# A change to a kernel

A Trainium2 kernel in Tile for eight cores. Each change is traced through the code before it is run; then its result is given, and at the end why.

## The inputs

From the reference program:

~~~python
D_MODEL = 2048
BATCH = 1
SEQ = 256
DEPTH = 1
GRID_W = 64
CTX_LEN = 256
N_HEADS_ATTN = 16
HEAD_DIM = 64
D_ATTN = N_HEADS_ATTN * HEAD_DIM
D_MIX = D_MODEL
D_CONV = D_MIX - D_ATTN
N_CONV_GROUPS = 16
CONV_WIDTH = 3
WIN_H = 8
WIN_W = 16
ROW_BLOCK = 2
D_FF = 5632
ROPE_BASE = 10000.0
EPS = 1e-6
N_MOD = 9
SPLITS = (D_ATTN, 2 * D_ATTN, 3 * D_ATTN, 3 * D_ATTN + D_CONV, 3 * D_ATTN + 2 * D_CONV)
D_IN = 3 * D_ATTN + 3 * D_CONV
kernel_name = "hybrid_na_shortconv_macaron_dit_layer"
_drawn_inputs = setup_float32
def setup_float32(seed: int = 0) -> dict:
    key = jax.random.key(0)
    ks = jax.random.split(key, 24)
    f32 = jnp.float32
    L, D = DEPTH, D_MODEL
    def nrm(k, shape, s):
        return jax.random.normal(k, shape, f32) * s
    def gain(k, shape):
        return 1.0 + 0.05 * jax.random.normal(k, shape, f32)
    return {
        "x": nrm(ks[0], (BATCH, SEQ, D), 1.0),
        "c": nrm(ks[1], (BATCH, D), 1.0),
        "ctx": nrm(ks[2], (BATCH, CTX_LEN, D), 1.0),
        "c_ctx": nrm(ks[3], (D,), 1.0),
        "w_ada": nrm(ks[4], (L, D, N_MOD * D), 0.5 * D ** -0.5),
        "b_ada": nrm(ks[5], (L, N_MOD * D), 0.02),
        "ff1_norm": gain(ks[6], (L, D)),
        "ff1_w_in": nrm(ks[7], (L, D, 2 * D_FF), D ** -0.5),
        "ff1_w_out": nrm(ks[8], (L, D_FF, D), D_FF ** -0.5),
        "mix_norm": gain(ks[9], (L, D)),
        "w_in": nrm(ks[10], (L, D, D_IN), D ** -0.5),
        "q_norm": gain(ks[11], (L, HEAD_DIM)),
        "k_norm": gain(ks[12], (L, HEAD_DIM)),
        "rpb": nrm(ks[13], (L, N_HEADS_ATTN, 2 * WIN_H - 1, 2 * WIN_W - 1), 0.1),
        "conv_w": nrm(ks[14], (L, CONV_WIDTH, D_CONV), CONV_WIDTH ** -0.5),
        "conv_b": nrm(ks[15], (L, D_CONV), 0.02),
        "out_norm_attn": gain(ks[16], (L, D_ATTN)),
        "out_norm_conv": gain(ks[17], (L, D_CONV)),
        "w_out": nrm(ks[18], (L, D_MIX, D), D_MIX ** -0.5),
        "ff2_norm": gain(ks[19], (L, D)),
        "ff2_w_in": nrm(ks[20], (L, D, 2 * D_FF), D ** -0.5),
        "ff2_w_out": nrm(ks[21], (L, D_FF, D), D_FF ** -0.5),
    }
def setup_float32(seed=0):
    import zlib
    import numpy as np
    out = dict(_drawn_inputs(seed))
    spreads = {}
    factors = {'ff1_norm': 7.116,
     'mix_norm': 2.911,
     'q_norm': 8.0,
     'k_norm': 8.0,
     'rpb': 40.716,
     'conv_b': 64.0,
     'out_norm_attn': 25.79,
     'out_norm_conv': 25.75,
     'ff2_norm': 8.0}
    for name, (base, spread) in spreads.items():
        noise = np.random.default_rng([zlib.crc32(name.encode()), seed]).standard_normal(out[name].shape)
        drawn = base * np.exp(spread * noise) if base else spread * noise
        out[name] = __import__('jax').numpy.asarray(drawn.astype(out[name].dtype))
    for name, factor in factors.items():
        out[name] = (out[name] * factor).astype(out[name].dtype)
    return out
def setup_inputs():
    return {k: jnp.asarray(v).astype(jnp.bfloat16) for k, v in setup_float32(0).items()}
~~~

## The kernel

This version passes the check below. Parts that the changes do not touch are left out, as marked.

~~~python
import numpy as np
import ml_dtypes
import concourse.bass as bass
import concourse.tile as tile
from concourse import mybir
BF = mybir.dt.bfloat16
F32 = mybir.dt.float32
F16 = mybir.dt.float16
HS = 2.0 ** -6
ALU = mybir.AluOpType
ACT = mybir.ActivationFunctionType
AX = mybir.AxisListType
GROUPS = [list(range(8))]
D = 2048
EPS = 1e-6
_ALL = ("core_a", "core_b", "hbm")
def input_shard_spec():
    return {
        "ff1_norm": (None, _ALL),
        "mix_norm": (None, _ALL),
        "ff2_norm": (None, _ALL),
        "rpb": (None, _ALL, None, None),
        "conv_w": (None, None, _ALL),
        "conv_b": (None, _ALL),
        "out_norm_attn": (None, _ALL),
        "out_norm_conv": (None, _ALL),
        "ff1_w_out": (None, _ALL, None),
    }
def _tables():
# ... lines 30 to 35 left out
    rope = np.stack([np.tile(cs.T, (2, 1)), np.tile(sn.T, (2, 1))], 1).astype(np.float32)
# ... lines 37 to 41 left out
    mask = np.tile(m, (2, 4))[::-1]
# ... lines 43 to 49 left out
def kernel(tc, ins, outs):
# ... lines 51 to 55 left out
    SYNC = mybir.DependencyInfo(mybir.DependencyClass.Sync, mybir.DependencyReason.DATA)
    pid = nc.sync.partition_id()
    ET = mybir.EngineType
# ... lines 59 to 64 left out
    ):
        def T(shape, dt=F32, name=None, tag=None, pool=ap, **kw):
            return pool.tile(shape, dt, name=name, tag=tag or name, **kw)
        nbank = [0]
        rot = list(range(8))
        def PS(shape, dt=F32):
            b = rot[nbank[0] % len(rot)]
            nbank[0] += 1
            return pp.tile(shape, dt, name=f"bank{b}", tag=f"bank{b}")
        hist = []
        def bulk(out, in_, depth=2, after=None):
            i = nc.sync.dma_start(out=out, in_=in_)
            if len(hist) >= depth:
                tc.add_manual_dep(i.ins, hist[-depth].ins.name, SYNC, reason="throttle")
            if after is not None:
                tc.add_manual_dep(i.ins, after.ins.name, SYNC, reason="throttle")
            hist.append(i)
            return i
# ... lines 83 to 99 left out
        ADA_SLOT = {1: "wq0", 0: "wq1", 2: "wm0", 4: "wm1", 3: "wm2", 5: "ada", 7: "wq0", 6: "wq1", 8: "wq2"}
        def load_ada(j):
            t = wp.tile([128, 16, 256], BF, name=f"ada{j}", tag=ADA_SLOT[j])
            for hf in range(2):
                bulk(t[:, hf * 8:(hf + 1) * 8, :], wada[:, hf * 8:(hf + 1) * 8, bass.ds(pid * 256 + j * 2048, 256)])
            ada_sb[j] = t
        load_ada(1)
        for cc in range(2):
# ... lines 108 to 112 left out
        eyf = T([128, 128], F32, "eyf", pool=cp)
        nc.gpsimd.dma_start(out=eyf[:], in_=eyef[:, :])
        w1v = ins["ff1_w_in"][0].rearrange("(k p) (s c) -> p k s c", p=128, s=2)
        w2v = ins["ff2_w_in"][0].rearrange("(k p) (s c) -> p k s c", p=128, s=2)
        def load_ffin(v, nm, ks, ts, after=None):
            for k in ks:
                t = wp.tile([128, 2, 704], BF, name=f"{nm}{k}", tag=f"ffin{k}")
                bulk(t[:], v[:, k, :, bass.ds(pid * 704, 704)], after=after)
                after = None
                ts.append(t)
        w1 = []
        load_ffin(w1v, "w1_", range(4), w1)
        w1o = [wp.tile([128, 2, 2048], BF, name=f"w1o{i}", tag=f"wq{i}") for i in (2,)]
# ... lines 126 to 155 left out
        def norm_a(i, t, nm):
            ss = T([128, 1], F32, f"{nm}ss{i}")
            junk = T([128, 2048], BF, f"junk{nm}{i}", tag="snd0")
            nc.scalar.activation(junk[:], t[:], ACT.Square, accum_out=ss[:])
            rs = T([128, 1], F32, f"{nm}rs{i}")
            rsqrt(rs[:], ss[:], 1.0 / D, EPS, [128, 1], f"{nm}{i}")
            nc.vector.tensor_scalar(t[:].bitcast(F16), t[:], rs[:], None, ALU.mult)
        def norm_b(xT, i, t):
            t16 = t[:].bitcast(F16)
            for g in range(2):
                ps = PS([128, 8, 128], F16)
                for k in range(8):
                    kk = g * 8 + k
                    nc.tensor.transpose(ps[:, k, :], t16[:, kk * 128:(kk + 1) * 128], ident16[:])
                (nc.vector.tensor_copy if g else nc.scalar.copy)(xT[:, g * 8:(g + 1) * 8, i * 128:(i + 1) * 128], ps[:])
# ... lines 171 to 181 left out
        def ada_mm(j):
            ps = PS([128, 2, 2], F32)
            for h in range(2):
                for k in range(16):
                    nc.tensor.matmul(ps[:, h, :], lhsT=ada_sb[j][:, k, h * 128:(h + 1) * 128], rhs=csv[:, k, :], start=(k == 0), stop=(k == 15))
            return ps
        def bias2(j, b=None):
            src = (pt[:, 12:30] if b is None else b[:]).rearrange("p (c j) -> p j c", c=2)[:, j]
            return src.unsqueeze(2).to_broadcast([128, 2, 2])
        def ada_scale(j, grow, dst, mul=1.0):
            ps = ada_mm(j)
            t = T([128, 2, 2], F32, f"adat{j}")
            nc.vector.tensor_tensor(t[:], ps[:], bias2(j, pb1), ALU.add)
            g = pt[:, grow:grow + 2].unsqueeze(2).to_broadcast([128, 2, 2])
            if mul != 1.0:
                nc.vector.scalar_tensor_tensor(dst, t[:], float(mul), g, ALU.mult, ALU.mult)
            else:
                nc.vector.tensor_tensor(dst, t[:], g, ALU.mult)
        def ada_shift(j, dst):
            ps = ada_mm(j)
            nc.vector.tensor_tensor(dst, ps[:], bias2(j), ALU.add)
        def ada_gate(j, dst, mul):
            ps = ada_mm(j)
            nc.vector.tensor_tensor(dst, ps[:], bias2(j), ALU.add)
            if mul != 1.0:
                nc.vector.tensor_scalar(dst, dst, mul, None, ALU.mult)
        def ag(out, in_, pat, stream=None, extra=()):
            pairs = [(out, in_, pat)] + list(extra)
            with tc.collective(replica_groups=GROUPS, shared_outs=[o for o, _, _ in pairs], sems=1, stream=stream) as cc:
                (recv,) = cc.sems
                n = 0
                for o, i, p in pairs:
                    n += cc.remote_dma_broadcast_einops(o, i, remote_sem=recv, repeat=p, sizes={"a": 4, "p": 16} if "(a p)" in p else None)
                cc.wait_inc(recv, n, acquire=[o for o, _, _ in pairs])
        def ag2(out, in_, out2, in2, mid=None):
            with tc.collective(replica_groups=GROUPS, shared_outs=[out, out2], sems=2) as cc:
                r0, r1 = cc.sems
                n0 = cc.remote_dma_broadcast_einops(out, in_, remote_sem=r0, repeat="R p f -> S p R f")
                if mid:
                    mid()
                n1 = cc.remote_dma_broadcast_einops(out2, in2, remote_sem=r1, repeat="R p f -> S p R f")
                cc.wait_inc(r0, n0, acquire=[out])
                cc.wait_inc(r1, n1, acquire=[out2])
        def a2a(out, in_, stream=None):
            with tc.collective(replica_groups=GROUPS, shared_outs=[out], sems=1, stream=stream) as cc:
                (recv,) = cc.sems
                n = cc.remote_dma_broadcast_einops(out, in_, remote_sem=recv, rearrange="R p S f -> S p R f")
                cc.wait_inc(recv, n, acquire=[out])
        m1s = T([128, 2, 4], F32, "m1s")
        m1 = T([128, 8, 2, 4], F32, "m1")
# ... lines 232 to 243 left out
        for qt in range(2):
            for h in range(2):
                for a in range(2):
                    off = h * 465 + (7 - (2 * qt + 1 - a)) * 31 + 15 - 63
                    src = bass.AP(rp[:].tensor, off, [[1, 64], [31, 4], [1, 64]])
                    nc.gpsimd.dma_start(out=bias[a * 64:(a + 1) * 64, qt, h, :].rearrange("p (r c) -> p r c", r=4), in_=src)
        def modulate_k(dst, src, mods, k, v):
            g, b = mods[:, k // 2, k % 2, v:v + 1], mods[:, k // 2, k % 2, 2 + v:3 + v]
            if k % 2:
                return nc.scalar.activation(dst, src, ACT.Identity, bias=b, scale=g)
            return nc.vector.tensor_scalar(dst, src, g, b, ALU.mult, ALU.add)
        def lhs_in(w, k, f):
            c = f * 128 if f < 5 else (768 + (f - 5) * 128 if f < 10 else 640)
            return w[k][:].rearrange("p s c -> p (s c)")[:, c:c + 128]
        hx = xnT
        hidx = T([128, 6, 256], F16, "hidx")
        hidc = T([128, 6, 256], F16, "hidc")
        nc.vector.memset(hidx[64:128, 5, :], 0.0)
        nc.vector.memset(hidc[64:128, 5, :], 0.0)
        def silu_to(src, n, nm, p=128):
            t = T([128, n], F32, nm, tag={"s5x": "s50", "s5c": "s51"}.get(nm, nm))
            nc.scalar.activation(t[:p], src, ACT.Silu)
            return t
        def swiglu(dst, s, lo, hi):
            nc.vector.scalar_tensor_tensor(dst[0:64], lo, HS, s[0:64], ALU.mult, ALU.mult)
            if hi is not None:
                nc.vector.scalar_tensor_tensor(dst[64:128], hi, HS, s[64:128], ALU.mult, ALU.mult)
        nbank[0] = 0
        banks = [PS([128, 512], F32) for _ in range(6)]
        rot[:] = [6, 7]
        for k in range(16):
            i = modulate_k(hx[:, k, :], xnT[:, k, :], m1, k, 0)
            if k == 0:
                m1_here = i
        load_ffin(w1v, "w1_", range(4, 8), w1, after=m1_here)
        ct = [T([128, 2048], BF, f"ct{i}", tag=f"rcv{i}") for i in range(2)]
        bulk(ct[0][:], ins["ctx"][0, 0:128, :])
        load_ffin(w1v, "w1_", range(8, 11), w1)
        bulk(ct[1][:], ins["ctx"][0, 128:256, :])
        load_ffin(w1v, "w1_", range(11, 16), w1)
        xs = T([128, 2, 256], BF, "xs")
        csd = T([128, 2, 256], BF, "csd")
        nc.sync.dma_start(out=xs[:], in_=ins["x"][0].rearrange("(t p) c -> p t c", p=128)[:, :, bass.ds(pid * 256, 256)])
        nc.sync.dma_start(out=csd[:], in_=ins["ctx"][0].rearrange("(t p) c -> p t c", p=128)[:, :, bass.ds(pid * 256, 256)])
        load_ada(2)
        load_ada(4)
        load_ada(3)
        w1o = [wp.tile([128, 2, 2048], BF, name=f"w1o{i}", tag=f"wq{i}") for i in range(2)] + w1o
        for k in range(6):
            n = 128 if k < 5 else 64
            bulk(w1o[k // 2][:n, k % 2, :], ins["ff1_w_out"][0, k * 128:k * 128 + n, :])
        wo = wp.tile([128, 16, 256], BF, name="wo", tag="wo")
        wov = ins["w_out"][0].rearrange("(k p) c -> p k c", p=128)
        load_ada(5)
        for hf in range(2):
            bulk(wo[:, hf * 8:(hf + 1) * 8, :], wov[:, hf * 8:(hf + 1) * 8, bass.ds(pid * 256, 256)])
        wmix = [wp.tile([128, 16, 2, 128], BF, name=f"wmix{i}", tag=f"wm{i}") for i in range(3)]
        wmv = ins["w_in"][0].rearrange("(k p) (s c) -> p k s c", p=128, s=6)
        for i in range(3):
            for k in range(0, 16, 4):
                for s in range(2):
                    bulk(wmix[i][:, k:k + 4, s, :], wmv[:, k:k + 4, 2 * i + s, bass.ds(pid * 128, 128)])
        for k in range(16):
            if k in (9, 12):
                i = (k - 9) // 3
                norm_a(i, ct[i], "c")
                norm_b(cnT, i, ct[i])
                if i == 1:
                    for kk in range(16):
                        modulate_k(cnT[:, kk, :], cnT[:, kk, :], m1, kk, 1)
            for i in range(5):
                nc.tensor.matmul(banks[i][:, 0:256], lhsT=lhs_in(w1, k, i), rhs=hx[:, k, :], start=(k == 0), stop=(k == 15), skip_group_check=True)
                nc.tensor.matmul(banks[i][:, 256:512], lhsT=lhs_in(w1, k, 5 + i), rhs=hx[:, k, :], start=False, stop=(k == 15), skip_group_check=True)
            nc.tensor.matmul(banks[5][:, 0:256], lhsT=lhs_in(w1, k, 10), rhs=hx[:, k, :], start=(k == 0), stop=(k == 15), skip_group_check=True)
        rot[:] = [6, 7, 5, 0, 1, 2, 3, 4]
        nbank[0] = 0
        prev = banks[5][64:128, 0:256]
        s5 = silu_to(banks[5][0:64, 0:256], 256, "s5x", 64)
        for i in range(5):
            s = silu_to(banks[i][:, 0:256], 256, f"sil{i % 2}")
            swiglu(hidx[:, i, :], s, prev, banks[i][0:64, 256:512])
            prev = banks[i][64:128, 256:512]
        swiglu(hidx[:, 5, :], s5, prev, None)
        hc = cnT
        class FFIn:
            def __init__(self, w, h, n, nm):
                self.w, self.h, self.n, self.nm = w, h, n, nm
                ps = PS([128, n], F32)
                for k in range(16):
                    nc.tensor.matmul(ps[:], lhsT=lhs_in(w, k, 10), rhs=h(k), start=(k == 0), stop=(k == 15))
                self.prev = ps[64:128, :]
                self.s5 = silu_to(ps[0:64, :], n, f"s5{nm}", 64)
            def pair(self, i, dst, dst5):
                n = self.n
                ps = PS([128, 2, n], F32)
                for s in range(2):
                    for k in range(16):
                        nc.tensor.matmul(ps[:, s, :], lhsT=lhs_in(self.w, k, 5 * s + i), rhs=self.h(k), start=(k == 0), stop=(k == 15))
                s = silu_to(ps[:, 0, :], n, f"sil{i % 2}")
                swiglu(dst, s, self.prev, ps[0:64, 1, :])
                self.prev = ps[64:128, 1, :]
                if i == 4:
                    swiglu(dst5, self.s5, self.prev, None)
# ... lines 347 to 349 left out
        class FF2In:
            def __init__(self, w, h, n, nm):
                self.w, self.h, self.n, self.nm = w, h, n, nm
                ps = PS([128, n + 1], F32)
                for k in range(16):
                    nc.tensor.matmul(ps[:], lhsT=lhs_in(w, k, 10), rhs=h[:, k, 0:n + 1], start=(k == 0), stop=(k == 15))
                self.ps0 = ps
            def begin(self, rb):
                n, self.rb, ps = self.n, rb, self.ps0
                bi = T([128, 1], F32, f"ffb5{self.nm}")
                nc.scalar.copy(bi[:], ps[:, n:n + 1])
                t = T([128, n], F32, f"fft5{self.nm}", tag="cgs")
                nc.vector.tensor_tensor(t[:], ps[:, 0:n], rb, ALU.mult)
                self.prev = (t[64:128], bi[64:128])
                self.s5 = T([128, n], F32, f"s5{self.nm}", tag=f"s5{self.nm[-1]}")
                nc.scalar.activation(self.s5[0:64], t[0:64], ACT.Silu, bias=bi[0:64], scale=1.0)
            def pair(self, i):
                n = self.n
                ps = PS([128, 2, n + 1], F32)
                for s in range(2):
                    for k in range(16):
                        nc.tensor.matmul(ps[:, s, :], lhsT=lhs_in(self.w, k, 5 * s + i), rhs=self.h[:, k, 0:n + 1], start=(k == 0), stop=(k == 15))
                return ps
            def finish(self, i, ps, dst, dst5):
                n = self.n
                bi = T([128, 2], F32, f"ffb{i % 3}")
                nc.scalar.copy(bi[:], ps[:, :, n])
                t = T([128, 2, n], F32, f"fft{i % 3}", tag=("ta0", "tb0", "tc0")[i % 3])
                nc.vector.tensor_tensor(t[:], ps[:, :, 0:n], self.rb.unsqueeze(1).to_broadcast([128, 2, n]), ALU.mult)
                s = T([128, n], F32, f"sil{i % 3}h", tag=f"sil{i % 2}")
                nc.scalar.activation(s[:], t[:, 0, :], ACT.Silu, bias=bi[:, 0:1], scale=1.0)
                nc.vector.scalar_tensor_tensor(dst[0:64], self.prev[0], self.prev[1], s[0:64], ALU.add, ALU.mult)
                nc.vector.scalar_tensor_tensor(dst[64:128], t[0:64, 1, :], bi[0:64, 1:2], s[64:128], ALU.add, ALU.mult)
                self.prev = (t[64:128, 1, :], bi[64:128, 1:2])
                if i == 4:
                    nc.vector.scalar_tensor_tensor(dst5[0:64], self.prev[0], self.prev[1], self.s5[0:64], ALU.add, ALU.mult)
        def shard_T(src, nm):
            o = T([128, 2, 256], F32, nm)
            ps = PS([128, 2, 256], BF)
            for h in range(2):
                for t in range(2):
                    nc.tensor.transpose(ps[:, h, t * 128:(t + 1) * 128], src[:, t, h * 128:(h + 1) * 128], ident)
            nc.vector.tensor_copy(o[:], ps[:])
            return o
        xTs = shard_T(xs, "xTs")
        cTs = shard_T(csd, "cTs")
        def ff1_out_half(hid, half):
            snd = T([128, 8, 256], F16, f"snd{half}")
            for S in range(8):
                d = S * 2 + half
                ps = PS([128, 256], F32)
                for k in range(6):
                    nc.tensor.matmul(ps[:], lhsT=w1o[k // 2][:, k % 2, d * 128:(d + 1) * 128], rhs=hid[:, k, :], start=(k == 0), stop=(k == 5))
                (nc.vector.tensor_copy if S % 2 else nc.scalar.copy)(snd[:, S, :], ps[:])
            return snd
        def resid(dst, rcv, base, gate):
            nc.vector.tensor_tensor(rcv[:, 0:4, :], rcv[:, 0:4, :], rcv[:, 4:8, :], ALU.add)
            nc.vector.tensor_tensor(rcv[:, 0:2, :], rcv[:, 0:2, :], rcv[:, 2:4, :], ALU.add)
            nc.vector.tensor_tensor(rcv[:, 0, :], rcv[:, 0, :], rcv[:, 1, :], ALU.add)
            nc.vector.scalar_tensor_tensor(dst, rcv[:, 0, :], gate, base, ALU.mult, ALU.add)
        def stats_col(dst, srcs, n):
            m = n // 128
            ps = PS([128, m], F32)
            for t in range(m):
                for i, q in enumerate(srcs):
                    nc.tensor.matmul(ps[:, t:t + 1], lhsT=q[:, t * 128:(t + 1) * 128], rhs=ones[:, 0:1], start=(i == 0), stop=(i == len(srcs) - 1))
            nc.vector.tensor_copy(dst, ps[:])
        def rstd_cols(r8, m, nm):
            r = T([128, m], F32, f"rc{nm}")
            nc.vector.tensor_reduce(r[:], r8.rearrange("p r m -> p m r"), AX.X, ALU.add)
            rsqrt(r[:], r[:], HS * HS / D, HS * HS * EPS, [128, m], f"c{nm}")
            return r
        def bcast_cols(dst, r, m, nm):
            ps = PS([128, m, 128], F32)
            for j in range(m):
                dg = T([128, 128], F32, f"dg{j}")
                nc.vector.tensor_scalar(dg[:], eyf[:], r[:, j:j + 1], None, ALU.mult)
                nc.tensor.matmul(ps[:, j, :], lhsT=onesf[:], rhs=dg[:], start=True, stop=True)
            nc.scalar.copy(dst, ps[:])
        FT = {"x": "xnT", "c": "cnT", "f0": "tok0", "f1": "tok1"}
        class Share:
            def __init__(self, n, nm):
                self.n, self.nm, self.m = n, nm, n // 128
                self.xb = T([128, 2, n + 2], F16, f"xb{nm}")
                self.sq = T([128, 2, n], BF, f"sq{nm}", tag="sq")
                self.full = T([128, 8, 2, n + 2], F16, f"full{nm}", tag=FT[nm])
                self.h = self.full[:].rearrange("p r h f -> p (r h) f")
                self.bufs()
            def shift(self, sh):
                nc.vector.tensor_copy(self.xb[:, :, self.n:self.n + 2], sh.unsqueeze(2).to_broadcast([128, 2, 2]))
            def half(self, h, x1, gm):
                nc.vector.tensor_scalar(self.xb[:, h, 0:self.n], x1, gm, None, ALU.mult)
                nc.scalar.activation(self.sq[:, h, :], x1, ACT.Square)
            def bufs(self):
                self.r8 = T([128, 8, self.m], F32, f"r8{self.nm}")
                self.col = T([128, self.m], F32, f"col{self.nm}")
            def stats(self):
                stats_col(self.col[:], [self.sq[:, 0, :], self.sq[:, 1, :]], self.n)
            def ap(self, h=None):
                if h is None:
                    return self.full[:].rearrange("p r h f -> p r (h f)"), self.xb[:].rearrange("p h f -> p (h f)")
                return self.full[:, :, h, :], self.xb[:, h, :]
            def rstd(self):
                return rstd_cols(self.r8[:], self.m, self.nm)
        gate1 = T([128, 2, 2], F32, "gate1")
        g2 = T([128, 2, 2], F32, "g2")
        s2 = T([128, 2, 2], F32, "s2")
        ada_gate(2, gate1[:], 0.5 / HS)
        ada_scale(4, 2, g2[:], HS)
        ada_shift(3, s2[:])
        for qt in range(2):
            nc.vector.tensor_tensor(bias[:, qt], bias[:, qt], mask.unsqueeze(1).to_broadcast([128, 2, 256]), ALU.add)
        GA = "R p f -> S p R f"
        A2 = "R p S f -> S p R f"
        x1 = xTs
        shx = Share(256, "x")
        shx.shift(s2[:, :, 0])
        shc = Share(256, "c")
        shc.shift(s2[:, :, 1])
        rcv = [T([128, 8, 256], F16, f"rcvx{h}", tag=f"rcv{h}") for h in range(2)]
        cx = tc.collective(replica_groups=GROUPS, shared_outs=[rcv[0][:], rcv[1][:], shx.full[:], shx.r8[:]], sems=4)
        cc = cx.__enter__()
        sm = cc.sems
        snd = ff1_out_half(hidx, 0)
        n = cc.remote_dma_broadcast_einops(rcv[0][:], snd[:], remote_sem=sm[0], rearrange=A2)
        cc.wait_inc(sm[0], n, acquire=[rcv[0][:]])
        snd = ff1_out_half(hidx, 1)
        n = cc.remote_dma_broadcast_einops(rcv[1][:], snd[:], remote_sem=sm[1], rearrange=A2)
        resid(x1[:, 0, :], rcv[0], xTs[:, 0, :], gate1[:, 0, 0:1])
        shx.half(0, x1[:, 0, :], g2[:, 0, 0:1])
        cc.wait_inc(sm[1], n, acquire=[rcv[1][:]])
        sndc = [ff1_out_half(hidc, 0)]
        resid(x1[:, 1, :], rcv[1], xTs[:, 1, :], gate1[:, 1, 0:1])
        shx.half(1, x1[:, 1, :], g2[:, 1, 0:1])
        o, i = shx.ap()
        n = cc.remote_dma_broadcast_einops(o, i, remote_sem=sm[2], repeat=GA)
        shx.stats()
        n2 = cc.remote_dma_broadcast_einops(shx.r8[:], shx.col[:], remote_sem=sm[3], repeat=GA)
        cc.wait_inc(sm[2], n, acquire=[shx.full[:]])
        cc.wait_inc(sm[3], n2, acquire=[shx.r8[:]])
        cx.__exit__(None, None, None)
        x1c = cTs
        rcv = [T([128, 8, 256], F16, f"rcvc{h}", tag=f"rcv{h}") for h in range(2)]
        cx = tc.collective(replica_groups=GROUPS, shared_outs=[rcv[0][:], rcv[1][:], shc.full[:], shc.r8[:]], sems=5)
        cc = cx.__enter__()
        sm = cc.sems
        n = cc.remote_dma_broadcast_einops(rcv[0][:], sndc[0][:], remote_sem=sm[0], rearrange=A2)
        cc.wait_inc(sm[0], n, acquire=[rcv[0][:]])
        sndc.append(ff1_out_half(hidc, 1))
        nc1 = cc.remote_dma_broadcast_einops(rcv[1][:], sndc[1][:], remote_sem=sm[1], rearrange=A2)
        w2 = []
        load_ffin(w2v, "w2_", range(6), w2)
        hmx = shx.h
        rcx = shx.rstd()
        resid(x1c[:, 0, :], rcv[0], cTs[:, 0, :], gate1[:, 0, 1:2])
        shc.half(0, x1c[:, 0, :], g2[:, 0, 1:2])
        o, i = shc.ap(0)
        nh0 = cc.remote_dma_broadcast_einops(o, i, remote_sem=sm[2], repeat=GA)
        cc.wait_inc(sm[1], nc1, acquire=[rcv[1][:]])
        qT = T([128, 256], F16, "qT")
        kT = T([128, 512], F16, "kT")
        vv = T([128, 4, 128], BF, "vv")
        qg = T([128, 2], F32, "qg")
        nc.vector.tensor_copy(qg[:, 0:1], qkg[:, 0:1])
        nc.vector.tensor_scalar(qg[:, 1:2], qkg[:, 1:2], 8.0, None, ALU.mult)
        scd = T([128, 1], F32, "scd")
        nc.vector.memset(scd[:], 64 * EPS)
        rbx = T([128, 256], F32, "rbx")
        bcast_cols(rbx[:].rearrange("p (a b) -> p a b", a=2), rcx, 2, "rx")
        def proj(s, h, ks=range(16), ps=None):
            ks = list(ks)
            ps = PS([128, 257], F32) if ps is None else ps
            for k in ks:
                nc.tensor.matmul(ps[:], lhsT=wmix[s // 2][:, k, s % 2, :], rhs=h[:, k, 0:257], start=(k == 0), stop=(k == 15))
            return ps
        def scaled(ps, rb, nm, tag):
            b = T([128, 1], F32, f"b{nm}")
            nc.scalar.copy(b[:], ps[:, 256:257])
            t = T([128, 256], F32, f"t{nm}", tag=tag)
            nc.vector.tensor_tensor(t[:], ps[:, 0:256], rb, ALU.mult)
            return t, b
        def head_a(ps, rb, j, nm, tag, dt):
            t, b = scaled(ps, rb, nm, tag)
            sq = T([128, 256], BF, f"hsq{nm}")
            nc.scalar.activation(sq[:], t[:], ACT.Square, bias=b[:], scale=1.0)
            g = T([128, 256], dt, f"hg{nm}")
            nc.vector.tensor_scalar(g[:], t[:], b[:], qg[:, j:j + 1], ALU.add, ALU.mult)
            return g, sq
        def head_ss(sq):
            ps = PS([128, 256], F32)
            nc.tensor.matmul(ps[:], lhsT=blk, rhs=sq[:], start=True, stop=True)
            return ps
        def head_sqrt(ps, nm, tag):
            r = T([128, 256], F32, f"hr{nm}", tag=tag)
            nc.scalar.activation(r[:], ps[:], ACT.Sqrt, bias=scd[:], scale=1.0)
            return r
        def head_rot_mm(g):
            ps = PS([128, 256], F32)
            nc.tensor.matmul(ps[:], lhsT=perm16[:], rhs=g[:], start=True, stop=True)
            return ps
        def head_rot(g, pr, r, dst, ta, tb):
            t1 = T([128, 256], F32, "rot1", tag=ta)
            t2 = T([128, 256], F32, "rot2", tag=tb)
            nc.vector.tensor_tensor(t1[:], g[:], rope[:, 0, :], ALU.mult)
            nc.vector.tensor_tensor(t2[:], pr[:], rope[:, 1, :], ALU.mult)
            nc.vector.reciprocal(r[:], r[:])
            nc.vector.tensor_tensor(t1[:], t1[:], t2[:], ALU.add)
            nc.vector.tensor_tensor(dst, t1[:], r[:], ALU.mult)
        def v_T(ps, rb, nm, tag, t0):
            t, b = scaled(ps, rb, nm, tag)
            vb = T([128, 256], BF, f"vb{nm}")
            nc.scalar.activation(vb[:], t[:], ACT.Identity, bias=b[:], scale=1.0)
            def fin():
                pv = PS([128, 2, 128], BF)
                for tt in range(2):
                    nc.tensor.transpose(pv[:, tt, :], vb[:, tt * 128:(tt + 1) * 128], ident)
                nc.scalar.copy(vv[:, t0:t0 + 2, :], pv[:])
            return fin
        qp = proj(0, hmx)
        kp = proj(1, hmx)
        gq, sqq = head_a(qp, rbx[:], 0, "q", "ta0", F16)
        resid(x1c[:, 1, :], rcv[1], cTs[:, 1, :], gate1[:, 1, 1:2])
        shc.half(1, x1c[:, 1, :], g2[:, 1, 1:2])
        o, i = shc.ap(1)
        nh1 = cc.remote_dma_broadcast_einops(o, i, remote_sem=sm[3], repeat=GA)
        vp = proj(2, hmx)
        prq = head_rot_mm(gq)
        rq = head_sqrt(head_ss(sqq), "q", "tc0")
        gk, sqk = head_a(kp, rbx[:], 1, "k", "ta1", F16)
        head_rot(gq, prq, rq, qT[:], "tb0", "cgs")
        shc.stats()
        n2 = cc.remote_dma_broadcast_einops(shc.r8[:], shc.col[:], remote_sem=sm[4], repeat=GA)
        cc.wait_inc(sm[2], nh0, acquire=[shc.full[:]])
        cc.wait_inc(sm[3], nh1, acquire=[shc.full[:]])
        cc.wait_inc(sm[4], n2, acquire=[shc.r8[:]])
        cx.__exit__(None, None, None)
        conv1 = proj(4, hmx)
        prk = head_rot_mm(gk)
        rk = head_sqrt(head_ss(sqk), "k", "tc1")
        vx_fin = v_T(vp, rbx[:], "vx", "ta0", 0)
        head_rot(gk, prk, rk, kT[:, 0:256], "tb1", "cgs")
        conv2 = proj(5, hmx)
        vx_fin()
        conv0 = proj(3, hmx)
        hmc = shc.h
        rcc = shc.rstd()
        load_ada(7)
        load_ada(6)
        load_ffin(w2v, "w2_", range(6, 16), w2)
        load_ada(8)
        w2o = [wp.tile([128, 2, 8, 256], BF, name=f"w2o{i}", tag=f"wq{i}") for i in range(3)]
        w2l = wp.tile([128, 4, 256], BF, name="w2l", tag="w2l")
        w2ov = ins["ff2_w_out"][0].rearrange("(r f) c -> f r c", r=8)
        c1t, c1b = scaled(conv1, rbx[:], "c1", "tb0")
        c2t, c2b = scaled(conv2, rbx[:], "c2", "tc0")
        zp = T([128, 258], F32, "zp", tag="xs")
        nc.vector.memset(zp[:], 0.0)
        nc.scalar.activation(c1t[:], c1t[:], ACT.Identity, bias=c1b[:], scale=1.0)
        nc.vector.scalar_tensor_tensor(zp[:, 1:257], c2t[:], c2b[:], c1t[:], ALU.add, ALU.mult)
        kcp = proj(1, hmc, range(0, 16, 2))
        proj(1, hmc, range(1, 16, 2), kcp)
        rbc = T([128, 256], F32, "rbc")
        bcast_cols(rbc[:].rearrange("p (a b) -> p a b", a=2), rcc, 2, "rc")
        vcp = proj(2, hmc)
        gc, sqc_ = head_a(kcp, rbc[:], 1, "kc", "ta1", F32)
        ssc = head_ss(sqc_)
        rkc = head_sqrt(ssc, "kc", "tc1")
        c0t, c0b = scaled(conv0, rbx[:], "c0", "csd")
        nc.vector.reciprocal(rkc[:], rkc[:])
        nc.vector.tensor_tensor(kT[:, 256:512], gc[:], rkc[:], ALU.mult)
        vc_fin = v_T(vcp, rbc[:], "vc", "ta0", 2)
# ... lines 621 to 623 left out
        gate2 = T([128, 2, 2], F32, "gate2")
        gate3 = T([128, 2, 2], F32, "gate3")
        g2s = T([128, 2, 2], F32, "g2s")
        UNITS = [(qt, h) for qt in range(2) for h in range(2)]
        scb = {u: PS([128, 512], F32) for u in UNITS}
        for u in UNITS:
            nc.tensor.matmul(scb[u][:, 0:256], lhsT=anti, rhs=bias[:, u[0], u[1], :], start=True, stop=False, skip_group_check=True)
        for u in UNITS:
            qt, h = u
            hp = slice(h * 64, (h + 1) * 64)
            nc.tensor.matmul(scb[u][:, 0:256], lhsT=qT[hp, qt * 128:(qt + 1) * 128], rhs=kT[hp, 0:256], start=False, stop=True, skip_group_check=True)
            nc.tensor.matmul(scb[u][:, 256:512], lhsT=qT[hp, qt * 128:(qt + 1) * 128], rhs=kT[hp, 256:512], start=False, stop=True, skip_group_check=True)
        prt = [T([128, 2, 512], F16, f"pr{qt}", tag=("hidx", "hidc")[qt]) for qt in range(2)]
        sums = T([128, 4], F32, "sums")
        dgs = {}
        def soft_a(u):
            qt, h = u
            i = qt * 2 + h
            nm = T([128, 1], F32, f"nm{i}")
            nc.vector.tensor_reduce(nm[:], scb[u][:], AX.X, ALU.max, negate=True)
            nc.scalar.activation(prt[qt][:, h, :], scb[u][:], ACT.Exp, bias=nm[:], accum_out=sums[:, i:i + 1])
        def soft_b(u):
            qt, h = u
            i = qt * 2 + h
            nc.vector.reciprocal(sums[:, i:i + 1], sums[:, i:i + 1])
            dgs[u] = T([128, 128], F16, f"sdg{i}")
            nc.vector.tensor_scalar(dgs[u][:], ident16[:], sums[:, i:i + 1], None, ALU.mult)
        def soft_c(u):
            qt, h = u
            ps = PS([128, 4, 128], F32)
            for kt in range(4):
                nc.tensor.matmul(ps[:, kt, :], lhsT=prt[qt][:, h, kt * 128:(kt + 1) * 128], rhs=dgs[u][:], start=True, stop=True)
            pT = T([128, 4, 128], F16, f"pT{qt}{h}", tag=f"t{'ab'[qt]}{h}")
            (nc.vector.tensor_copy if h else nc.scalar.copy)(pT[:], ps[:])
            return pT
        def pv(qt, pts):
            po = [PS([128, 128], F32) for _ in range(2)]
            for h in range(2):
                for kt in range(4):
                    nc.tensor.matmul(po[h][:], lhsT=vv[:, kt, :], rhs=pts[h][:, kt, :], start=(kt == 0), stop=(kt == 3))
            asn = T([128, 128], BF, f"asn{qt}")
            asq = T([128, 128], BF, f"asq{qt}")
            for h in range(2):
                hp = slice(h * 64, (h + 1) * 64)
                nc.vector.tensor_scalar(asn[hp], po[h][hp], pt[hp, 6:7], None, ALU.mult)
                nc.scalar.activation(asq[hp], po[h][hp], ACT.Square)
            return asn, asq
# ... lines 671 to 677 left out
        cx = tc.collective(replica_groups=GROUPS, shared_outs=[cvf[:], c8[:]] + [t[:] for t in af + a8], sems=4)
        cc = cx.__enter__()
        sm = cc.sems
# ... lines 681 to 699 left out
        yc = T([128, 256], F32, "yc")
# ... lines 701 to 707 left out
        n2 = cc.remote_dma_broadcast_einops(cvf[:], cvs[:], remote_sem=sm[2], repeat=GA)
        ada_scale(7, 4, g3[:], HS)
        stats_col(ccol[:], [csq[:]], 256)
        n2 += cc.remote_dma_broadcast_einops(c8[:], ccol[:], remote_sem=sm[2], repeat=GA)
        cc.wait_inc(sm[0], n0, acquire=[af[0][:], a8[0][:]])
        cc.wait_inc(sm[1], n1, acquire=[af[1][:], a8[1][:]])
        cc.wait_inc(sm[2], n2, acquire=[cvf[:], c8[:]])
        cx.__exit__(None, None, None)
        ada_shift(6, s3[:])
        SQC = float(np.sqrt(1024.0))
        nc.vector.tensor_scalar(g2s[:], gate2[:], SQC, None, ALU.mult)
        shf = [Share(128, f"f{t}") for t in range(2)]
        for t in range(2):
            shf[t].shift(s3[:, :, 0])
        def norm_rows(dst, r8, m, nm):
            r = T([128, m], F32, f"nr{nm}")
            nc.vector.tensor_reduce(r[:], r8.rearrange("p r m -> p m r"), AX.X, ALU.add)
            rsqrt(r[:], r[:], 1.0, 1024 * EPS, [128, m], f"w{nm}")
            bcast_cols(dst, r, m, nm)
        def w_out_mm(ps, s, src, tok):
            for h in range(2):
                for r in range(8):
                    nc.tensor.matmul(ps[:, h, :], lhsT=wo[:, s * 8 + r, h * 128:(h + 1) * 128], rhs=src[:, r, tok], start=(r == 0), stop=(r == 7))
# ... lines 731 to 739 left out
        norm_rows(rrc[:], c8[:], 2, "cv")
        xc = T([128, 2, 256], F32, "xc", tag="cTs")
        x2s = []
        for h in range(2):
            nc.vector.scalar_tensor_tensor(xc[:, h, :], pc[:, h, :], g2s[:, h, 0:1], rrc[:].rearrange("p a b -> p (a b)"), ALU.mult, ALU.mult)
            nc.vector.tensor_tensor(x1[:, h, :], x1[:, h, :], xc[:, h, :], ALU.add)
        cx = tc.collective(replica_groups=GROUPS, shared_outs=[t[:] for f in shf for t in (f.full, f.r8)], sems=4)
        cc = cx.__enter__()
        sm = cc.sems
        ns = []
        for t in range(2):
            tok = slice(t * 128, (t + 1) * 128)
            for h in range(2):
                nc.vector.scalar_tensor_tensor(xc[:, h, tok], pa[t][:, h, :], g2s[:, h, 0:1], rra[t][:, 0, :], ALU.mult, ALU.mult)
                nc.vector.tensor_tensor(x1[:, h, tok], x1[:, h, tok], xc[:, h, tok], ALU.add)
                shf[t].half(h, x1[:, h, tok], g3[:, h, 0:1])
            x2s.append(x1[:, :, tok])
            o, i = shf[t].ap()
            ns.append(cc.remote_dma_broadcast_einops(o, i, remote_sem=sm[2 * t], repeat=GA))
            shf[t].stats()
            ns.append(cc.remote_dma_broadcast_einops(shf[t].r8[:], shf[t].col[:], remote_sem=sm[2 * t + 1], repeat=GA))
        for t in range(2):
            cc.wait_inc(sm[2 * t], ns[2 * t], acquire=[shf[t].full[:]])
            cc.wait_inc(sm[2 * t + 1], ns[2 * t + 1], acquire=[shf[t].r8[:]])
        cx.__exit__(None, None, None)
        ada_gate(8, gate3[:], 0.5)
        for k in range(5):
            bulk(w2o[k // 2][:, k % 2], w2ov[k * 128:(k + 1) * 128, :, bass.ds(pid * 256, 256)])
        for r in range(8):
            bulk(w2l[r * 16:(r + 1) * 16], ins["ff2_w_out"][0, r * 704 + 640:(r + 1) * 704, :].rearrange("(a p) c -> p a c", p=16)[:, :, bass.ds(pid * 256, 256)])
        gbc = T([128, 2, 128], F32, "gbc", tag="tb0")
        for h in range(2):
            nc.vector.tensor_copy(gbc[:, h, :], gate3[:, h, 0:1].to_broadcast([128, 128]))
        gps = PS([128, 256], F32)
        for h in range(2):
            nc.tensor.matmul(gps[:, h * 128:(h + 1) * 128], lhsT=gbc[:, h, :], rhs=eyf[:], start=True, stop=True)
        gtok = T([128, 256], F32, "gtok", tag="yc")
        nc.scalar.copy(gtok[:], gps[:])
        hid2, lo2 = [], []
        x2tok = T([128, 2, 256], F32, "x2tok", tag="cTs")
        for t in range(2):
            hs = T([128, 5, 128], BF, f"hs{t}", tag=("hidx", "hidc")[t])
            ls = T([64, 128], BF, f"ls{t}")
            hf_ = [T([128, 8, 3, 128], BF, f"hfa{t}", tag=("xnT", "cnT")[t]), T([128, 8, 2, 128], BF, f"hfb{t}", tag=f"snd{t}")]
            lf = T([128, 4, 128], BF, f"lf{t}", tag=("sq", "csd")[t])
            ff2 = FF2In(w2, shf[t].h, 128, f"f{t}")
            rb2 = T([128, 128], F32, f"rb2{t}")
            for i in range(5):
                ps = ff2.pair(i)
                if i == 0:
                    bcast_cols(rb2[:].unsqueeze(1), shf[t].rstd(), 1, f"f{t}")
                    ff2.begin(rb2[:])
                ff2.finish(i, ps, hs[:, i, :], ls)
                if i == 2:
                    ag(hf_[0][:].rearrange("p r a f -> p r (a f)"), hs[:, 0:3, :].rearrange("p a f -> p (a f)"), "R p f -> S p R f")
            ag(hf_[1][:].rearrange("p r a f -> p r (a f)"), hs[:, 3:5, :].rearrange("p a f -> p (a f)"), "R p f -> S p R f",
               extra=[(lf[:], ls[:], "R (a p) f -> S (R p) a f")])
            hid2.append(hf_)
            lo2.append(lf)
            pst = PS([128, 256], F32)
            for h in range(2):
                nc.tensor.transpose(pst[:, h * 128:(h + 1) * 128], x2s[t][:, h, :], eyf[:])
            nc.scalar.copy(x2tok[:, t, :], pst[:])
        for t in range(2):
            ps = PS([128, 256], F32)
            seq = [(hid2[t][0][:, r, a, :], w2o[a // 2][:, a % 2, r, :]) for a in range(3) for r in range(8)]
            seq += [(hid2[t][1][:, r, a, :], w2o[(3 + a) // 2][:, (3 + a) % 2, r, :]) for a in range(2) for r in range(8)]
            seq += [(lo2[t][:, a, :], w2l[:, a, :]) for a in range(4)]
            for i, (l, r) in enumerate(seq):
                nc.tensor.matmul(ps[:], lhsT=l, rhs=r, start=(i == 0), stop=(i == len(seq) - 1))
            ot = T([128, 256], F32, f"ot{t}", tag=f"ta{t}")
            nc.vector.tensor_tensor(ot[:], ps[:], gtok[:], ALU.mult)
            ob = T([128, 256], BF, f"ob{t}")
            nc.vector.tensor_tensor(ob[:], ot[:], x2tok[:, t, :], ALU.add)
            of = T([128, 8, 256], BF, f"of{t}", tag=f"rcv{t}")
            ag(of[:], ob[:], "R p f -> S p R f")
            nc.sync.dma_start(out=outs[0][0, t * 128:(t + 1) * 128, :], in_=of[:].rearrange("p r f -> p (r f)"))
~~~

## The check

Each version is built for the chip and then run in the instruction-level simulator with its race detector on. The run must end, and the outputs must be finite and agree with the reference within bounds. A version can fail by a data race, a semaphore race, a deadlock, NaN or inf, wrong values, a read of memory that it has not written, or a refusal by the build. The simulator fills memory that was never written with NaN and refuses most reads of bytes that still belong to an earlier tile. Tile gives a tile its slot at its first write; tiles of one tag take their slots in the order in which the code first writes them, while other ready work may be reordered; a deadlock over slots is found when the kernel is built.

## Change 1, to the kernel above

~~~diff
--- before.py
+++ after.py
@@ -275,12 +275,12 @@
             i = modulate_k(hx[:, k, :], xnT[:, k, :], m1, k, 0)
             if k == 0:
                 m1_here = i
-        load_ffin(w1v, "w1_", range(4, 8), w1, after=m1_here)
+        load_ffin(w1v, "w1_", range(4, 5), w1, after=m1_here)
         ct = [T([128, 2048], BF, f"ct{i}", tag=f"rcv{i}") for i in range(2)]
         bulk(ct[0][:], ins["ctx"][0, 0:128, :])
-        load_ffin(w1v, "w1_", range(8, 11), w1)
+        load_ffin(w1v, "w1_", range(5, 8), w1)
         bulk(ct[1][:], ins["ctx"][0, 128:256, :])
-        load_ffin(w1v, "w1_", range(11, 16), w1)
+        load_ffin(w1v, "w1_", range(8, 16), w1)
         xs = T([128, 2, 256], BF, "xs")
         csd = T([128, 2, 256], BF, "csd")
         nc.sync.dma_start(out=xs[:], in_=ins["x"][0].rearrange("(t p) c -> p t c", p=128)[:, :, bass.ds(pid * 256, 256)])
@@ -304,8 +304,8 @@
                 for s in range(2):
                     bulk(wmix[i][:, k:k + 4, s, :], wmv[:, k:k + 4, 2 * i + s, bass.ds(pid * 128, 128)])
         for k in range(16):
-            if k in (9, 12):
-                i = (k - 9) // 3
+            if k in (8, 12):
+                i = (k - 8) // 4
                 norm_a(i, ct[i], "c")
                 norm_b(cnT, i, ct[i])
                 if i == 1:
@@ -393,15 +393,13 @@
             return o
         xTs = shard_T(xs, "xTs")
         cTs = shard_T(csd, "cTs")
-        def ff1_out_half(hid, half):
-            snd = T([128, 8, 256], F16, f"snd{half}")
-            for S in range(8):
+        def ff1_out_part(hid, half, snd, Ss):
+            for S in Ss:
                 d = S * 2 + half
                 ps = PS([128, 256], F32)
                 for k in range(6):
                     nc.tensor.matmul(ps[:], lhsT=w1o[k // 2][:, k % 2, d * 128:(d + 1) * 128], rhs=hid[:, k, :], start=(k == 0), stop=(k == 5))
                 (nc.vector.tensor_copy if S % 2 else nc.scalar.copy)(snd[:, S, :], ps[:])
-            return snd
         def resid(dst, rcv, base, gate):
             nc.vector.tensor_tensor(rcv[:, 0:4, :], rcv[:, 0:4, :], rcv[:, 4:8, :], ALU.add)
             nc.vector.tensor_tensor(rcv[:, 0:2, :], rcv[:, 0:2, :], rcv[:, 2:4, :], ALU.add)
@@ -462,50 +460,54 @@
         GA = "R p f -> S p R f"
         A2 = "R p S f -> S p R f"
         x1 = xTs
+        x1c = cTs
         shx = Share(256, "x")
         shx.shift(s2[:, :, 0])
         shc = Share(256, "c")
         shc.shift(s2[:, :, 1])
-        rcv = [T([128, 8, 256], F16, f"rcvx{h}", tag=f"rcv{h}") for h in range(2)]
-        cx = tc.collective(replica_groups=GROUPS, shared_outs=[rcv[0][:], rcv[1][:], shx.full[:], shx.r8[:]], sems=4)
+        rx = [T([128, 8, 256], F16, f"rcvx{h}", tag=f"rcv{h}") for h in range(2)]
+        rc = [T([128, 8, 256], F16, f"rcvc{h}", tag=f"tok{h}") for h in range(2)]
+        cx = tc.collective(replica_groups=GROUPS, sems=9,
+                           shared_outs=[t[:] for t in rx + rc] + [shx.full[:], shx.r8[:], shc.full[:], shc.r8[:]])
         cc = cx.__enter__()
         sm = cc.sems
-        snd = ff1_out_half(hidx, 0)
-        n = cc.remote_dma_broadcast_einops(rcv[0][:], snd[:], remote_sem=sm[0], rearrange=A2)
-        cc.wait_inc(sm[0], n, acquire=[rcv[0][:]])
-        snd = ff1_out_half(hidx, 1)
-        n = cc.remote_dma_broadcast_einops(rcv[1][:], snd[:], remote_sem=sm[1], rearrange=A2)
-        resid(x1[:, 0, :], rcv[0], xTs[:, 0, :], gate1[:, 0, 0:1])
+        LO, HI = range(4), range(4, 8)
+        def send(hid, half, rcv, sem, mid=None):
+            snd = T([128, 8, 256], F16, f"snd{half}")
+            ff1_out_part(hid, half, snd, LO)
+            if mid:
+                mid()
+            ff1_out_part(hid, half, snd, HI)
+            return cc.remote_dma_broadcast_einops(rcv[half][:], snd[:], remote_sem=sem, rearrange=A2)
+        n = send(hidx, 0, rx, sm[0])
+        cc.wait_inc(sm[0], n, acquire=[rx[0][:]])
+        n = send(hidx, 1, rx, sm[1])
+        resid(x1[:, 0, :], rx[0], xTs[:, 0, :], gate1[:, 0, 0:1])
         shx.half(0, x1[:, 0, :], g2[:, 0, 0:1])
-        cc.wait_inc(sm[1], n, acquire=[rcv[1][:]])
-        sndc = [ff1_out_half(hidc, 0)]
-        resid(x1[:, 1, :], rcv[1], xTs[:, 1, :], gate1[:, 1, 0:1])
-        shx.half(1, x1[:, 1, :], g2[:, 1, 0:1])
-        o, i = shx.ap()
-        n = cc.remote_dma_broadcast_einops(o, i, remote_sem=sm[2], repeat=GA)
-        shx.stats()
-        n2 = cc.remote_dma_broadcast_einops(shx.r8[:], shx.col[:], remote_sem=sm[3], repeat=GA)
-        cc.wait_inc(sm[2], n, acquire=[shx.full[:]])
-        cc.wait_inc(sm[3], n2, acquire=[shx.r8[:]])
-        cx.__exit__(None, None, None)
-        x1c = cTs
-        rcv = [T([128, 8, 256], F16, f"rcvc{h}", tag=f"rcv{h}") for h in range(2)]
-        cx = tc.collective(replica_groups=GROUPS, shared_outs=[rcv[0][:], rcv[1][:], shc.full[:], shc.r8[:]], sems=5)
-        cc = cx.__enter__()
-        sm = cc.sems
-        n = cc.remote_dma_broadcast_einops(rcv[0][:], sndc[0][:], remote_sem=sm[0], rearrange=A2)
-        cc.wait_inc(sm[0], n, acquire=[rcv[0][:]])
-        sndc.append(ff1_out_half(hidc, 1))
-        nc1 = cc.remote_dma_broadcast_einops(rcv[1][:], sndc[1][:], remote_sem=sm[1], rearrange=A2)
+        cc.wait_inc(sm[1], n, acquire=[rx[1][:]])
+        def x_res():
+            resid(x1[:, 1, :], rx[1], xTs[:, 1, :], gate1[:, 1, 0:1])
+            shx.half(1, x1[:, 1, :], g2[:, 1, 0:1])
+            o, i = shx.ap()
+            return cc.remote_dma_broadcast_einops(o, i, remote_sem=sm[2], repeat=GA)
+        nx = []
+        nc0 = send(hidc, 0, rc, sm[4], lambda: nx.append(x_res()))
+        def x_stats():
+            shx.stats()
+            nx.append(cc.remote_dma_broadcast_einops(shx.r8[:], shx.col[:], remote_sem=sm[3], repeat=GA))
+            cc.wait_inc(sm[2], nx[0], acquire=[shx.full[:]])
+            cc.wait_inc(sm[3], nx[1], acquire=[shx.r8[:]])
+            cc.wait_inc(sm[4], nc0, acquire=[rc[0][:]])
+        nc1 = send(hidc, 1, rc, sm[5], x_stats)
         w2 = []
         load_ffin(w2v, "w2_", range(6), w2)
         hmx = shx.h
-        rcx = shx.rstd()
-        resid(x1c[:, 0, :], rcv[0], cTs[:, 0, :], gate1[:, 0, 1:2])
+        resid(x1c[:, 0, :], rc[0], cTs[:, 0, :], gate1[:, 0, 1:2])
         shc.half(0, x1c[:, 0, :], g2[:, 0, 1:2])
         o, i = shc.ap(0)
-        nh0 = cc.remote_dma_broadcast_einops(o, i, remote_sem=sm[2], repeat=GA)
-        cc.wait_inc(sm[1], nc1, acquire=[rcv[1][:]])
+        nh0 = cc.remote_dma_broadcast_einops(o, i, remote_sem=sm[6], repeat=GA)
+        cc.wait_inc(sm[5], nc1, acquire=[rc[1][:]])
+        rcx = shx.rstd()
         qT = T([128, 256], F16, "qT")
         kT = T([128, 512], F16, "kT")
         vv = T([128, 4, 128], BF, "vv")
@@ -515,7 +517,6 @@
         scd = T([128, 1], F32, "scd")
         nc.vector.memset(scd[:], 64 * EPS)
         rbx = T([128, 256], F32, "rbx")
-        bcast_cols(rbx[:].rearrange("p (a b) -> p a b", a=2), rcx, 2, "rx")
         def proj(s, h, ks=range(16), ps=None):
             ks = list(ks)
             ps = PS([128, 257], F32) if ps is None else ps
@@ -566,22 +567,23 @@
                 nc.scalar.copy(vv[:, t0:t0 + 2, :], pv[:])
             return fin
         qp = proj(0, hmx)
+        bcast_cols(rbx[:].rearrange("p (a b) -> p a b", a=2), rcx, 2, "rx")
         kp = proj(1, hmx)
         gq, sqq = head_a(qp, rbx[:], 0, "q", "ta0", F16)
-        resid(x1c[:, 1, :], rcv[1], cTs[:, 1, :], gate1[:, 1, 1:2])
+        resid(x1c[:, 1, :], rc[1], cTs[:, 1, :], gate1[:, 1, 1:2])
         shc.half(1, x1c[:, 1, :], g2[:, 1, 1:2])
         o, i = shc.ap(1)
-        nh1 = cc.remote_dma_broadcast_einops(o, i, remote_sem=sm[3], repeat=GA)
+        nh1 = cc.remote_dma_broadcast_einops(o, i, remote_sem=sm[7], repeat=GA)
         vp = proj(2, hmx)
         prq = head_rot_mm(gq)
         rq = head_sqrt(head_ss(sqq), "q", "tc0")
         gk, sqk = head_a(kp, rbx[:], 1, "k", "ta1", F16)
         head_rot(gq, prq, rq, qT[:], "tb0", "cgs")
         shc.stats()
-        n2 = cc.remote_dma_broadcast_einops(shc.r8[:], shc.col[:], remote_sem=sm[4], repeat=GA)
-        cc.wait_inc(sm[2], nh0, acquire=[shc.full[:]])
-        cc.wait_inc(sm[3], nh1, acquire=[shc.full[:]])
-        cc.wait_inc(sm[4], n2, acquire=[shc.r8[:]])
+        n2 = cc.remote_dma_broadcast_einops(shc.r8[:], shc.col[:], remote_sem=sm[8], repeat=GA)
+        cc.wait_inc(sm[6], nh0, acquire=[shc.full[:]])
+        cc.wait_inc(sm[7], nh1, acquire=[shc.full[:]])
+        cc.wait_inc(sm[8], n2, acquire=[shc.r8[:]])
         cx.__exit__(None, None, None)
         conv1 = proj(4, hmx)
         prk = head_rot_mm(gk)
@@ -589,7 +591,6 @@
         vx_fin = v_T(vp, rbx[:], "vx", "ta0", 0)
         head_rot(gk, prk, rk, kT[:, 0:256], "tb1", "cgs")
         conv2 = proj(5, hmx)
-        vx_fin()
         conv0 = proj(3, hmx)
         hmc = shc.h
         rcc = shc.rstd()
@@ -608,6 +609,7 @@
         nc.vector.scalar_tensor_tensor(zp[:, 1:257], c2t[:], c2b[:], c1t[:], ALU.add, ALU.mult)
         kcp = proj(1, hmc, range(0, 16, 2))
         proj(1, hmc, range(1, 16, 2), kcp)
+        vx_fin()
         rbc = T([128, 256], F32, "rbc")
         bcast_cols(rbc[:].rearrange("p (a b) -> p a b", a=2), rcc, 2, "rc")
         vcp = proj(2, hmc)
@@ -767,14 +769,6 @@
             bulk(w2o[k // 2][:, k % 2], w2ov[k * 128:(k + 1) * 128, :, bass.ds(pid * 256, 256)])
         for r in range(8):
             bulk(w2l[r * 16:(r + 1) * 16], ins["ff2_w_out"][0, r * 704 + 640:(r + 1) * 704, :].rearrange("(a p) c -> p a c", p=16)[:, :, bass.ds(pid * 256, 256)])
-        gbc = T([128, 2, 128], F32, "gbc", tag="tb0")
-        for h in range(2):
-            nc.vector.tensor_copy(gbc[:, h, :], gate3[:, h, 0:1].to_broadcast([128, 128]))
-        gps = PS([128, 256], F32)
-        for h in range(2):
-            nc.tensor.matmul(gps[:, h * 128:(h + 1) * 128], lhsT=gbc[:, h, :], rhs=eyf[:], start=True, stop=True)
-        gtok = T([128, 256], F32, "gtok", tag="yc")
-        nc.scalar.copy(gtok[:], gps[:])
         hid2, lo2 = [], []
         x2tok = T([128, 2, 256], F32, "x2tok", tag="cTs")
         for t in range(2):
@@ -790,6 +784,15 @@
                     bcast_cols(rb2[:].unsqueeze(1), shf[t].rstd(), 1, f"f{t}")
                     ff2.begin(rb2[:])
                 ff2.finish(i, ps, hs[:, i, :], ls)
+                if i == 1 and t == 0:
+                    gbc = T([128, 2, 128], F32, "gbc", tag="tb0")
+                    for h in range(2):
+                        nc.vector.tensor_copy(gbc[:, h, :], gate3[:, h, 0:1].to_broadcast([128, 128]))
+                    gps = PS([128, 256], F32)
+                    for h in range(2):
+                        nc.tensor.matmul(gps[:, h * 128:(h + 1) * 128], lhsT=gbc[:, h, :], rhs=eyf[:], start=True, stop=True)
+                    gtok = T([128, 256], F32, "gtok", tag="yc")
+                    nc.scalar.copy(gtok[:], gps[:])
                 if i == 2:
                     ag(hf_[0][:].rearrange("p r a f -> p r (a f)"), hs[:, 0:3, :].rearrange("p a f -> p (a f)"), "R p f -> S p R f")
             ag(hf_[1][:].rearrange("p r a f -> p r (a f)"), hs[:, 3:5, :].rearrange("p a f -> p (a f)"), "R p f -> S p R f",
~~~

### Trace

1. Hunks in order.
 - `load_ffin` ranges become 4, 5-7, 8-15 around the two `ct` loads (tags `ffin*`, `rcv0/1`).
 - `norm_a`/`norm_b` for ctx move from k=9,12 to k=8,12.
 - `ff1_out_half` becomes `ff1_out_part(hid, half, snd, Ss)`.
 - Two collectives (4 and 5 semaphores) merge into one with 9. The ctx receive tiles move from tags `rcv0/1` to `tok0/1`, and `send`, `x_res`, `x_stats` interleave the work.
 - `rcx` moves after the wait on `sm[5]`, and the `rbx` broadcast after `qp`.
 - Semaphores 2, 3, 4 of the old second collective become 6, 7, 8.
 - `vx_fin()` moves after `kcp`.
 - The `gbc`/`gps`/`gtok` block moves into the FF2 loop at t=0, i=1.

2. Load order. `w1` is appended by range(4), 4, 5-7, 8-15, so `w1[k]` is still index k for k=0, 5 and 15. `(k - 8) // 4` gives 0 at k=8 and 1 at k=12, so `ct[0]` and `ct[1]` are each normalised once, and the `i == 1` modulation follows both. Transposes use `rot` = [6, 7], and the open groups hold banks 0-5, so no bank is shared.

3. `ff1_out_part`. LO is 0..3 and HI is 4..7; d runs half, 2+half, ..., 14+half. All eight rows of `snd` are written before `remote_dma_broadcast_einops` reads them. LO and HI exist before `send` is called, and `nc0` is bound before `x_stats` runs, since `x_stats` is called inside the later `send(hidc, 1, ...)`. `nx[0]` comes from the lambda during the previous send and `nx[1]` from `x_stats` itself.

4. Semaphores by index:
 - `sm[0]`: rx0
 - `sm[1]`: rx1
 - `sm[2]`: shx.full
 - `sm[3]`: shx.r8
 - `sm[4]`: rc0
 - `sm[5]`: rc1
 - `sm[6]`: shc half 0
 - `sm[7]`: shc half 1
 - `sm[8]`: shc.r8

 Each has one send and one `wait_inc` with that send's count. Nine indices match `sems=9`. No wait can be met by another transfer's increments.

5. Can the merged order hang? Sends and waits run: rx0, wait 0, rx1, wait 1, shx.full, rc0, shx.r8, waits 2, 3, 4, rc1, shc0, wait 5, shc1, shc.r8, waits 6, 7, 8. Every wait names a send that stands earlier in the same program on every core. A core at wait 4 needs only peers' rc0, which precedes their own wait 4. No circle.

6. Entering one collective now needs `shc.full` (tag `cnT`) and the `tok` slots as well. `cnT`'s old readers are the ctx FF1 matmuls through `hc`; `hidc` is consumed later, and the uses at 347-349 are left out but stand before the collective. The earlier `tok` users lie in left-out lines. The printed later users are `Share(128, "f0")` and `Share(128, "f1")`, created after the last read of `rc`. Sizes: `rc` needs 8·256·2 = 4096 bytes and `f0` 8·2·130·2 = 4160, so the slot does not grow.

7. Is each receive tile read after its wait? `resid(x1[:, 0])` follows wait 0; `x_res` reads `rx[1]` after wait 1; `rc[0]` is read after `send(hidc, 1, ...)`, which contains wait 4; `rc[1]` after wait 5. `qp` reads `shx.h` after wait 2, and `shx.rstd()` reads `r8` after wait 3. Waits 2 and 3, which stood before the removed `cx.__exit__`, are both reissued.

8. Does `snd1` get overwritten while the rx1 send still reads it? Its second tile under tag `snd1` is a new tile whose slot comes free only after the release, and that depends on all accessors, the send included. `snd0` follows the same rule. For tag `sq`: `shx.stats()` reads `sqx` in `x_stats`, before `shc.half(0, ...)` first writes `sqc`. Ordered.

9. `shx.ap()` is sent in `x_res` after `shift`, half 0 and half 1 have all filled `xb`, so 2·258 columns are written. `shx.stats()` then fills `col` before its send.

10. Banks from `qp` on, counted modulo 8: qp 0, rbx broadcast 1, kp 2, vp 3, prq 4, q sum 5, stats 6, conv1 7, prk 0, k sum 1, conv2 2, conv0 3, kcp 4, pv of `vx_fin` 5, rbc broadcast 6, vcp 7. The risky reuses: prk over qp, which `head_a` has read; conv2 over kp, read by `head_a`; conv0 over vp, read by `v_T`; vcp over conv1, read by `scaled(conv1, ...)` standing before `kcp`. Each earlier tile's last reader precedes the new writer in code.

11. `rbx` is written after `qp` but before `head_a(qp, rbx[:], ...)`. `vbvx` has its own tag, so `vx_fin` later still finds it, and `vv[:, 0:2]` is written before `pv` reads it.

12. The moved `gbc` takes tag `tb0`. In `finish(1)`, `t` has tag `("ta0", "tb0", "tc0")[1]` = `tb0`, and `self.prev = (t[64:128, 1, :], ...)` is read by `finish(2)`, after `gbc` in code. Does `gbc` deadlock or overwrite? With one slot, `gbc`'s first write must wait for the release of `fft1`, which depends on the `finish(2)` read. That read needs `fft2` (tag `tc0`), `sil0`, `ffb2` and pair 2's bank; none depends on `gbc`, `gps` or `gtok`. Other ready work may pass the blocked copy, so `finish(2)` goes first, then `gbc`.

13. The next `tb0` tile is `fft1` at i=4. It waits for `gbc`'s release, which needs the `gps` matmuls, which need only `gbc` and `eyf`. The `gps` bank's next tenant is eight allocations later, after pairs 2-4 and into t=1, while `gps` is read by `scalar.copy` to `gtok`. The chain is fft1, finish(2), gbc, gps, fft4: no cycle.

14. `gtok` (tag `yc`) is written once at t=0, i=1 and read in the final loop; `gate3` is filled by `ada_gate(8, ...)` earlier. `yc`'s old reads precede. Operands are SBUF and PSUM on Vector, Scalar and Tensor only, all legal.

15. Weighing: no missing write, mixed semaphore or bank clash was found. The riskiest access is `gbc` on `tb0` while `self.prev` still points into that slot; it is closed because the `finish(2)` read depends on nothing behind `gbc`, so it can be scheduled ahead. A residual risk is a scheduler that would not step past the blocked copy, which would appear as a deadlock at the build. The forecast is a pass.

Verdict before the run: it passes the check (chance of passing: 73 in 100).

### Result

The version deadlocked.

~~~text
concourse.bass_interp.DeadlockException: Deadlock detected!
Tile gbc_2300 (needed by I-2301, InstTensorCopy from kernel.py::790) is waiting for a slot of tag 'tb0' of pool 'act' (bufs=1); all of that tag's slots are held by fft1_2294.
If the tiles on a line above must be live at the same time, raise bufs= for their tag or give some of them another tag.
Core 0, ins I-2302, InstTensorCopy from kernel.py::790 deadlocked waiting for instruction I-2301, InstTensorCopy from kernel.py::790 to start in instruction I-2302
Core 0, ins I-2304, InstMatmult from kernel.py::793 deadlocked waiting for instruction I-2301, InstTensorCopy from kernel.py::790 to complete in instruction I-2304
Core 0, ins I-2305, InstMatmult from kernel.py::793 deadlocked waiting for instruction I-2302, InstTensorCopy from kernel.py::790 to complete in instruction I-2305
Core 0, ins I-2305, InstMatmult from kernel.py::793 deadlocked waiting for instruction I-2304, InstMatmult from kernel.py::793 to start in instruction I-2305
Core 0, ins I-2307, InstTensorCopy from kernel.py::795 deadlocked waiting for instruction I-2305, InstMatmult from kernel.py::793 to complete in instruction I-2307
Core 0, ins I-2307, InstTensorCopy from kernel.py::795 deadlocked waiting for instruction I-2304, InstMatmult from kernel.py::793 to complete in instruction I-2307
Core 0, ins I-2309, InstMatmult from kernel.py::371 deadlocked waiting for instruction I-2305, InstMatmult from kernel.py::793 to start in instruction I-2309
Core 0, ins I-2310, InstMatmult from kernel.py::371 deadlocked waiting for instruction I-2309, InstMatmult from kernel.py::371 to start in instruction I-2310
Core 0, ins I-2311, InstMatmult from kernel.py::371 deadlocked waiting for instruction I-2310, InstMatmult from kernel.py::371 to start in instruction I-2311
Core 0, ins I-2312, InstMatmult from kernel.py::371 deadlocked waiting for instruction I-2311, Ins
~~~

## Trying a fix

The message says that `gbc_2300` waits for the only `tb0` slot, held by `fft1_2294`. The move into the loop at `i == 1` set this off. `finish(1)` leaves `self.prev` pointing into `fft1`, and its last reader is `finish(2)`, which needs the matmuls of pair 2. On TensorE these stand behind the `gps` matmuls: I-2309 (line 371) waits for I-2305 (line 793) to start, and I-2305 needs the copies I-2301 and I-2302 (line 790). Those need `tb0`, so the circle closes. I-2307 (line 795) fills `gtok`. The message is cut at I-2312. `gbc` needs a slot whose holder has no reader behind `gps`. `tb1` supplies it at the new place: its last printed tile, `pT11`, also has 1024 bytes per partition. No second such slip shows in the printed lines.

~~~diff
--- before.py
+++ after.py
@@ -786,5 +786,5 @@
                 ff2.finish(i, ps, hs[:, i, :], ls)
                 if i == 1 and t == 0:
-                    gbc = T([128, 2, 128], F32, "gbc", tag="tb0")
+                    gbc = T([128, 2, 128], F32, "gbc", tag="tb1")
                     for h in range(2):
                         nc.vector.tensor_copy(gbc[:, h, :], gate3[:, h, 0:1].to_broadcast([128, 128]))
~~~

`gbc` no longer waits for `fft1`, so the `gps` matmuls can start and pair 2 can follow. The `tb1` slot keeps its 1024 bytes, and no printed reader of it stands after the block. Left-out lines may use `tb1`, but likely only with readers before the FF2 loop. A race in the merged collective could have been hidden by the deadlock; its nine semaphores each have one send and one wait. A pass is likely. Chance of passing: 85 in 100.

The patched version passed the check.

The run confirms that `tb0` was the fault for the check: with `gbc` on `tb1` the version passes; it was not run on a chip. The patch cures the circle and gives up no printed part of the change, since the block stays at `i == 1`. That left-out lines read `tb1` only before the FF2 loop was a guess, marked as likely; the pass agrees with it. The run tested the merged collective only together with the rest.

## Why change 1 failed

The rule comes from the message: a tile waits until its tag's slot is released, and here a later matmul waits for the earlier one to start. A slot's release must therefore not hang on work queued behind the tile that waits for it. Before change 1 the block stood ahead of the loop, so `gbc` held `tb0` before `fft1` did, and its matmuls needed only `gbc` and `eyf`.

On a chip. The build stops while the instructions are being ordered, so no program exists and nothing reaches a chip.

The trace in hindsight. Step 12 went wrong. It reached the right slot and reader, then claimed that "none depends on `gbc`, `gps` or `gtok`" because no data flowed there. The Trainium skill's PSUM page says that matmuls start and complete in program order on TensorE, so the queue was an edge worth adding; that page speaks of the stream as issued, and that these matmuls also keep the order of the code is shown by the message.

Step 13 inherits the error: its chain "fft1, finish(2), gbc, gps, fft4" needs pair 2 to run before `gps`, while the code writes `gps` ahead of `ff2.pair(2)`. Step 15 repeats it in saying that the `finish(2)` read "depends on nothing behind `gbc`". It named a deadlock at the build as a residual risk, but put it below a pass. The patched version leaves that order of matmuls alone and changes only the slot.

To carry over. When a new tile takes a one-slot tag, find the readers of the tile holding that slot, and check whether any of them needs work, such as a matmul, that its engine's queue keeps behind work that needs the new tile.
